# A change to a kernel

A Trainium2 kernel in raw Bass for eight cores. Each change is traced through the code before it is run; then its result is given, and at the end why.

## The inputs

From the reference program:

~~~python
D_MODEL = 1024
BATCH = 8
SEQ = 4096
DEPTH = 2
DEC_BATCH = 8
DEC_SEQ = 32
PAST_LEN = 4096
CHUNK = 64
N_EVEN = (DEPTH + 1) // 2
N_ODD = DEPTH // 2
POOL_GROUPS = 4
POOL_WINDOWS = (2, 4, 8, 16)
POOL_WIDTH = D_MODEL // 2
POOL_GROUP_DIM = POOL_WIDTH // POOL_GROUPS
POOL_HIST = max(POOL_WINDOWS) - 1
ATT_WIDTH = D_MODEL // 2
ATT_HEADS = 8
ATT_HEAD_DIM = ATT_WIDTH // ATT_HEADS
LEFT_CHUNKS = 8
BAND = LEFT_CHUNKS * CHUNK
REL_CLIP = 128
ML_WIDTH = D_MODEL
ML_HEADS = 4
ML_HEAD_DIM = ML_WIDTH // ML_HEADS
EVEN_IN = 2 * POOL_WIDTH + 4 * ATT_WIDTH
ODD_IN = 5 * ML_WIDTH + 2 * ML_HEADS
RMS_EPS = 1e-6
LN_EPS = 1e-6
def setup_inputs(seed: int = 0) -> dict:
    key = jax.random.key(seed)
    ks = jax.random.split(key, 20)
    nrm = jax.random.normal
    f32 = jnp.float32
    cache_rows = min(BAND, PAST_LEN)
    b_i = 0.1 * nrm(ks[16], (N_ODD, ML_HEADS), f32)
    b_f = jnp.linspace(3.0, 6.0, ML_HEADS, dtype=f32)[None, :] + 0.1 * nrm(ks[17], (N_ODD, ML_HEADS), f32)
    return {
        "x_prompt": nrm(ks[0], (BATCH, SEQ, D_MODEL), f32),
        "x_sample": nrm(ks[1], (DEC_BATCH, DEC_SEQ, D_MODEL), f32),
        "cache_pool": nrm(ks[2], (N_EVEN, DEC_BATCH, POOL_HIST, POOL_WIDTH), f32),
        "cache_k": nrm(ks[3], (N_EVEN, DEC_BATCH, cache_rows, ATT_HEADS, ATT_HEAD_DIM), f32),
        "cache_v": nrm(ks[4], (N_EVEN, DEC_BATCH, cache_rows, ATT_HEADS, ATT_HEAD_DIM), f32),
        "state_C": 0.05 * nrm(ks[5], (N_ODD, DEC_BATCH, ML_HEADS, ML_HEAD_DIM, ML_HEAD_DIM), f32),
        "state_n": 0.5 * jnp.abs(nrm(ks[6], (N_ODD, DEC_BATCH, ML_HEADS, ML_HEAD_DIM), f32)),
        "state_m": nrm(ks[7], (N_ODD, DEC_BATCH, ML_HEADS), f32),
        "norm_pre": 1.0 + 0.05 * nrm(ks[8], (DEPTH, D_MODEL), f32),
        "norm_post": 1.0 + 0.05 * nrm(ks[9], (DEPTH, D_MODEL), f32),
        "w_in_even": nrm(ks[10], (N_EVEN, D_MODEL, EVEN_IN), f32) * D_MODEL ** -0.5,
        "w_pool_mix": nrm(ks[11], (N_EVEN, POOL_GROUPS, POOL_GROUP_DIM, POOL_GROUP_DIM), f32) * POOL_GROUP_DIM ** -0.5,
        "pool_scale": 1.0 + 0.1 * nrm(ks[12], (N_EVEN, POOL_WIDTH), f32),
        "rel_bias": 0.5 * nrm(ks[13], (N_EVEN, ATT_HEADS, 2 * REL_CLIP + 1), f32),
        "w_out_even": nrm(ks[14], (N_EVEN, POOL_WIDTH + ATT_WIDTH, D_MODEL), f32) * (POOL_WIDTH + ATT_WIDTH) ** -0.5,
        "w_in_odd": nrm(ks[15], (N_ODD, D_MODEL, ODD_IN), f32) * D_MODEL ** -0.5,
        "b_gate_odd": jnp.concatenate([b_i, b_f], axis=-1),
        "mlstm_norm": 1.0 + 0.05 * nrm(ks[18], (N_ODD, ML_WIDTH), f32),
        "w_out_odd": nrm(ks[19], (N_ODD, ML_WIDTH, D_MODEL), f32) * ML_WIDTH ** -0.5,
    }
~~~

## The kernel

This version passes the check below. Parts that the changes do not touch are left out, as marked.

~~~python
import numpy as np
from contextlib import ExitStack
import concourse.bass as bass
import concourse.mybir as mybir
from concourse.bass_utils import run_bass_kernel_spmd
F32 = mybir.dt.float32
BF16 = mybir.dt.bfloat16
ALU = mybir.AluOpType
AF = mybir.ActivationFunctionType
AX = mybir.AxisListType
D = 1024
T = 4096
NS = 32
NMT = 8
NCH = 32
POOLW = (2, 4, 8, 16)
EPS = 1e-6
class Sig:
    def __init__(self, nc, stack, name, marks, by=1):
        self.name = name
        self.sem = stack.enter_context(nc.semaphore("s_" + name))
        self.marks = marks
        self.by = by
        self.n = 0
        self.layer = 0
# ... lines 26 to 30 left out
    def tick(self, *key):
        self.n += self.by
        self.marks[self.flat(key)] = self.n
        return self.sem, self.by
    def at(self, *key):
        if "second" not in self.marks:
            return self.sem, 1
        return self.sem, self.marks[self.flat(key)]
    def now(self):
        return self.sem, self.n
# ... lines 41 to 44 left out
    def wait_ge(self, sem, value):
        if self.met.get(sem.name, 0) < value:
            self.met[sem.name] = value
            self.e.wait_ge(sem, value)
class Banks:
    def __init__(self, marks, ring, layer=0):
        self.marks = marks
        self.layer = layer
        self.size = ring
        self.area = {}
        self.before = {}
# ... lines 56 to 58 left out
        self.before[key] = [self.held[a] for a in areas if a in self.held]
        for a in areas:
            self.held[a] = key
        self.area[key] = areas
    def ring(self, key):
# ... lines 64 to 76 stand in the diff
    "a_sq", "a_h", "a_bank", "a_tanh", "a_exp", "a_e4", "a_post", "a_kT", "a_m", "a_C", "a_hc", "a_ctr",
    "v_const", "v_e4", "v_hT", "v_V", "v_gate", "v_pool", "v_mix", "v_PT", "v_nrm", "v_att", "v_y",
    "v_m", "v_wv", "v_S", "v_st", "v_C", "v_out", "v_oT", "v_sg",
# ... lines 80 to 86 stand in the diff
W0_COL = {"u": 0, "q": 512, "k": 1024, "V": 1536, "gp": 2048, "ga": 2560}
GROUPS = (((0, 0, 4),), ((-1, 0, 4),), ((-2, 0, 3), (3, 3, 4)), ((-3, 0, 2), (2, 2, 4)), ((-4, 0, 1), (1, 1, 4)))
# ... lines 89 to 93 left out
def l0_order(banks):
    order = []
# ... lines 96 to 98 left out
    def after(n, *s):
        later.append([n, s])
# ... lines 101 to 106 left out
    def dense(item):
        kind = item[0]
        if kind == "call":
            order.extend(s for s in item[1:] if s[0] != "ld" or s[1] < 4 * NMT)
            return
        banks.ring(item)
        order.append(item)
# ... lines 114 to 121 stand in the diff
        return {"hT": 0.45, "mix": 0.25, "call": 0.0, "pool_p": 0.2}.get(item[0], 1.73)
    def in_proj(m):
        items = []
        for j in range(4):
            items.append(("V", m, j))
            if m == NMT - 1:
                items.append(("kt", m, j))
        for kind in ("k", "u", "q", "gp", "ga"):
            for c in range(3 if kind == "ga" else 4):
# ... lines 131 to 154 stand in the diff
                items.append(("out", g, 1))
# ... lines 156 to 164 stand in the diff
        step("sq", g)
        step("h", g)
        step("ld", g + 2)
    for g in (2, 3):
        step("sq", g)
    pending = []
    for r in range(-1, NMT):
        items = round_items(r)
        groups = groups_of(r) if r >= 0 else []
        total = sum(cost(i) for i in items)
        done = 0.0
        spread = len(groups) if r + 1 < NMT else 8
        for n, (hp, j) in enumerate(groups):
            banks.fill(("S", r, hp, j), "S")
            step("qk", r, hp, j)
# ... lines 180 to 191 stand in the diff
            dense(items.pop(0))
    while pending:
        pv(banks, order, *pending.pop(0))
    for item in round_items(NMT):
        dense(item)
    while later:
        passed()
    sample_order(banks, order)
    return order
def pv(banks, order, m, hp, j):
    if j == 0:
        banks.fill(("nd", m, hp), "nd")
    order.append(("pv", m, hp, j))
    if j == 4:
        order.append(("norm", m, hp))
def sample_order(banks, order):
# ... lines 208 to 213 left out
    banks.ring(("s_cpool",))
    order.append(("s_cpool",))
    for kind in ("u", "q", "k", "gp", "ga"):
# ... lines 217 to 222 stand in the diff
    banks.ring(("s_mix",))
    order.append(("s_mix",))
    for hp in range(4):
        banks.fill(("S", "s", hp, 0), "S")
        banks.fill(("nd", "s", hp), "nd")
        order.append(("s_att", hp))
# ... lines 229 to 235 stand in the diff
def rows_of(c):
    return NS if c == "s" else 128
# ... lines 238 to 241 left out
def l1_order(banks):
    order = []
# ... lines 244 to 250 left out
    def after(n, s):
        later.append([n, s])
    def put(s):
        kind = s[0]
        if kind in ("hT", "kT", "outT", "ctr", "cin"):
            banks.ring(s)
        elif kind in ("q", "gate", "k", "v", "o", "z", "out") and s not in banks.area:
            lead(s)
        elif kind in ("S", "gT"):
# ... lines 260 to 265 left out
        if kind in ("q", "gate", "k", "v", "o", "z", "out"):
# ... lines 267 to 287 left out
    def dense(c):
        r = tile_of(c)
        new = tile_chunks(r)[0] == c
        items = [("gate", r)] if new else []
        items += [("k", c, 0), ("k", c, 1), ("o", c, 0), ("z", c, 0), ("o", c, 1), ("z", c, 1), ("v", c, 0), ("v", c, 1)]
        if new:
            items += [("q", r, fc) for fc in range(8)]
        return items
# ... lines 296 to 376 left out
def build_nc(marks):
    nc = bass.Bass("TRN2", target_bir_lowering=False)
    def din(name, shape):
        return nc.dram_tensor(name, shape, F32, kind="ExternalInput").ap()
    def dout(name, shape):
        return nc.dram_tensor(name, shape, F32, kind="ExternalOutput").ap()
# ... lines 383 to 390 left out
    gpre = din("gpre", [128, 2, 8])
    gpost = din("gpost", [128, 2, D])
# ... lines 393 to 395 left out
    pscale = din("pscale", [128, 4])
# ... lines 397 to 399 left out
    corr = din("corr", [128, 4, 16])
    ident = din("ident", [128, 128])
# ... lines 402 to 420 left out
    x1d = nc.dram_tensor("x1d", [T, D], F32, kind="Internal").ap()
    x1sd = nc.dram_tensor("x1sd", [NS, D], F32, kind="Internal").ap()
    with ExitStack() as st:
        S = {n: Sig(nc, st, n, marks) for n in SIGNALS}
# ... lines 425 to 432 left out
        with ExitStack() as st0:
            def sb0(name, shape, dt=F32):
                return st0.enter_context(nc.sbuf_tensor(name, shape, dt))
# ... lines 436 to 438 left out
            E4 = sb0("E4", [128, 8, 4, 128], BF16)
            kR = sb0("kR", [128, 4, 12, 128], BF16)
            Vr = sb0("Vr", [128, 12, 512], BF16)
            qT = sb0("qT", [128, 2, 4, 512], BF16)
            xr = sb0("xr", [128, 2, D])
            h = sb0("h", [128, 2, D], BF16)
            hT = sb0("hT", [128, 8, 512], BF16)
            uT = sb0("uT", [128, 4, 528])
            gpT = sb0("gpT", [128, 4, 512], BF16)
            gaT = sb0("gaT", [128, 4, 512], BF16)
            pooledT = sb0("pooledT", [128, 4, 512], BF16)
            tA = sb0("tA", [128, 2, 528])
            tB = sb0("tB", [128, 2, 528])
            mixedT = sb0("mixedT", [128, 9, 512], BF16)
            ex = sb0("ex", [128, 3, 2, 512], BF16)
            tg = sb0("tg", [128, 2, 512])
            rr = sb0("rr", [128, 512])
            ysb = sb0("ysb", [128, D])
            xq = sb0("xq", [128, 2, D])
            junk = sb0("junk", [128, D], BF16)
            identf = sb0("identf", [128, 128])
            identb = sb0("identb", [128, 128], BF16)
            gpre_t = sb0("gpre_t", [128, 2, 8])
            gpost_t = sb0("gpost_t", [128, D])
            wmixb = sb0("wmixb", [128, 4, 128], BF16)
            pscale_t = sb0("pscale_t", [128, 4])
            corr_t = sb0("corr_t", [128, 4, 16])
            twos = sb0("twos", [128, 64], BF16)
            nhalf = sb0("nhalf", [128, 1])
            nb = sb0("nb", [128, 8, 2])
# ... lines 469 to 471 left out
            prs = sb0("prs", [128, 2, 2])
            ostg = tA[:, :, 0:512]
            biasf = xq[:].rearrange("p a (h d q) -> p (a h) d q", d=2, q=128)
            maskf = ysb[:, 0:256].rearrange("p (d q) -> p d q", d=2)
            hTs = tg[:, 0, 0:128].bitcast(BF16).rearrange("p (k t) -> p k t", k=8)
            uTs = tg[:, 0, 128:320].rearrange("p (g t) -> p g t", g=4)
            qTs = tg[:, 0, 320:384].bitcast(BF16).rearrange("p (g t) -> p g t", g=4)
            kTs = tg[:, 0, 384:448].bitcast(BF16).rearrange("p (g t) -> p g t", g=4)
            tgs = tg[:, 1, 0:256].rearrange("p (k g t) -> p k g t", k=2, g=4)
# ... lines 481 to 488 left out
            B = Banks(marks, 4)
            order = l0_order(B)
            gs_all = [(m, hp, j) for m in range(NMT) for hp, j in groups_of(m)]
            ex_slot = {k: n % 3 for n, k in enumerate(gs_all)}
            ex_prev = {k: gs_all[n - 3] if n >= 3 else None for n, k in enumerate(gs_all)}
            def bank(key):
                return pD[:, B.area[key][0], :]
            def att_chunk(m, hp):
                return 4 + hp if hp or m % 2 == 0 else 8
            def w_of(kind):
                return S["d_w" + {"kt": "k", "ut": "u"}.get(kind, kind)].at(0)
            def pe0(e):
                q = Seq(e)
                def need_free(key):
                    for sv in B.free(key, S):
# ... lines 504 to 529 left out
                for s in order:
# ... lines 531 to 587 left out
                    elif kind == "out" and s[1] != "s":
                        g, hf = s[1:]
# ... lines 590 to 654 left out
            def act0(e):
                q = Seq(e)
                def from_bank(key, out, src):
                    q.wait_ge(*S["pe_bank"].at(key))
                    e.copy(out=out, in_=src).then_inc(*S["a_bank"].tick(key))
                    B.emptied(key, S["a_bank"], *key)
                def square_out(key, nt, par):
                    q.wait_ge(*S["pe_out"].at(key))
                    q.wait_ge(*S["a_sq"].now())
# ... lines 664 to 675 stand in the diff
                        q.wait_ge(*S["a_sq"].now())
                        q.wait_ge(*S["a_post"].now())
                        e.activation(out=junk[:], in_=xr[:, g % 2, :], func=AF.Square, scale=1.0 / 32.0, accum_out=ms[:, g:g + 1]).then_inc(*S["a_sq"].tick(g))
                    elif kind == "h":
                        g = s[1]
                        q.wait_ge(*S["g_rs"].at(g))
                        if g >= 2:
                            q.wait_ge(*S["pe_hT"].at("hT", g - 2))
# ... lines 684 to 742 left out
                    elif kind == "kTc":
                        q.wait_ge(*S["pe_hT"].at(s))
                        src = bank(s).bitcast(BF16).rearrange("p (k t) -> p k t", k=8)[:, 0:4, :]
# ... lines 746 to 749 left out
                    elif kind == "s_feat":
                        src = bank(s)[:, 0:4 * NS].rearrange("p (c t) -> p c t", c=4)
# ... lines 752 to 764 left out
                    elif kind == "s_att":
# ... lines 766 to 770 left out
                        e.activation(out=ex[0:NS, hp % 2, :, 4 * NS:5 * NS], in_=pS[0:NS, :, 4 * NS:5 * NS], func=AF.Exp,
                                     scale=0.125).then_inc(*S["a_exp"].tick("s", hp))
# ... lines 773 to 778 left out
            def tanh_before(s, n):
                return tanhs[tanh_at[s] - n] if tanh_at[s] >= n else None
# ... lines 781 to 787 stand in the diff
                        q.wait_ge(*S["pe_bank"].at("mix", NMT - 1, 3))
                    elif m:
                        q.wait_ge(*S["pe_bank"].at("mix", m - 1, 3))
                    if m == NMT - 1:
                        q.wait_ge(*S["d_o0"].at("v", 3))
                        q.wait_ge(*S["d_o1"].at("k", 3))
# ... lines 794 to 821 stand in the diff
                    q.wait_ge(*S["v_nrm"].now())
                    e.tensor_tensor(out=r, in0=r, in1=gate, op=ALU.mult).then_inc(*S["v_nrm"].tick("rg", m, hp))
                    q.wait_ge(*S["v_nrm"].now())
                    if m == "s" and hp == 0:
                        q.wait_ge(*S["pe_out"].at("out", 4 * NMT - 1, 1))
                    elif m != "s" and m:
# ... lines 828 to 853 stand in the diff
                    if s[0] == "gp":
                        if m:
                            q.wait_ge(*S["v_mix"].at(m - 1, 3))
                        out = gpT[:, c, :]
                    else:
                        if m:
                            q.wait_ge(*S["v_nrm"].at("rg", m - 1, c))
                        out = gaT[:, c, :]
                    e.scalar_tensor_tensor(out=out, in0=tg[:, tanh_slot(s), :], scalar=1.0, in1=bank(s), op0=ALU.add,
                                           op1=ALU.mult).then_inc(*S["v_gate"].tick(s))
                    B.emptied(s, S["v_gate"], *s)
                def hT_out(key, out, nt, *ev):
                    q.wait_ge(*S["pe_hT"].at(key))
                    src = bank(key).bitcast(BF16).rearrange("p (k t) -> p k t", k=8)[:, :, 0:nt]
                    e.tensor_tensor(out=out, in0=src, in1=gpre_t[:, 0, :].unsqueeze(2).to_broadcast([128, 8, nt]), op=ALU.mult).then_inc(*S["v_hT"].tick(*ev))
                    B.emptied(key, S["v_hT"], *ev)
# ... lines 870 to 877 stand in the diff
                        q.wait_ge(*S["v_e4"].now())
                    if kind == "hT":
                        g = s[1]
                        hT_out(s, hT[:, :, (g % 4) * 128:(g % 4 + 1) * 128], 128, g)
                    elif kind == "V":
# ... lines 883 to 886 left out
                        e.tensor_copy(out=Vr[:, (4 * m + j) % 12, :], in_=bank(s)).then_inc(*S["v_V"].tick(s))
                        if m < NMT - 1:
# ... lines 889 to 896 stand in the diff
                        q.wait_ge(*S["pe_bank"].at(key))
                        q.wait_ge(*S["v_gate"].at("gp", m, 3))
                        if m:
                            q.wait_ge(*S["pe_out"].at("out", 4 * m - 1, 1))
                        e.scalar_tensor_tensor(out=mixedT[:, g, :], in0=bank(key), scalar=pscale_t[:, g:g + 1], in1=gpT[:, g, :], op0=ALU.mult,
                                               op1=ALU.mult).then_inc(*S["v_mix"].tick(m, g))
                        B.emptied(key, S["v_mix"], m, g)
                    elif kind == "qk":
# ... lines 905 to 911 left out
                        else:
                            i0, i1, d0 = TABLED[j]
                            lo = max(i0, parts(m, j)[0][1])
                            x = ex[:, b, :, lo * 128:i1 * 128].rearrange("p h (i t) -> p h i t", t=128)
                            t = E4[:, h0:h0 + 2, d0 + lo - i0:d0 + i1 - i0, :]
                        e.tensor_tensor(out=x, in0=x, in1=t, op=ALU.mult).then_inc(*S["v_PT"].tick(s[1:]))
                    elif kind == "norm":
# ... lines 919 to 926 stand in the diff
                        q.wait_ge(*S["a_tanh"].at(s))
                        src = bank(s)[:, 0:4 * NS].rearrange("p (c t) -> p c t", c=4)
                        e.scalar_tensor_tensor(out=(gpT if s[1] == "gp" else gaT)[:, :, 0:NS], in0=tgs[:, 0 if s[1] == "gp" else 1, :, :], scalar=1.0, in1=src,
                                               op0=ALU.add, op1=ALU.mult).then_inc(*S["v_gate"].tick(s))
                        B.emptied(s, S["v_gate"], *s)
                    elif kind == "s_tok" and s[1] == "V":
                        q.wait_ge(*S["pe_bank"].at(s))
# ... lines 934 to 940 stand in the diff
                        q.wait_ge(*S["pe_out"].at("out", 4 * NMT - 1, 1))
                        for g in range(4):
                            i = e.scalar_tensor_tensor(out=mixedT[:, g, 0:NS], in0=bank(s)[:, g * NS:(g + 1) * NS], scalar=pscale_t[:, g:g + 1],
# ... lines 944 to 958 left out
            def pool0(e):
                q = Seq(e)
                def sums(m, ut, n):
# ... lines 962 to 964 left out
                    for g in (2, 3):
                        w = POOLW[g]
                        last = ut[:, g, :]
                        base, lo, k, i = 16 - (w - 1), -(w - 1), 1, 0
# ... lines 969 to 972 left out
                        while k < w:
                            lo = lo + k
                            cnt = n - lo
                            hi = base + k
# ... lines 977 to 979 left out
                            last, base, k, i = tB[:, i % 2, :], 0, 2 * k, i + 1
                def rstd(g, nt, col):
                    q.wait_ge(*S["a_sq"].at(g))
                    e.tensor_scalar(out=ms[0:nt, col:col + 1], in0=ms[0:nt, col:col + 1], scalar1=EPS, scalar2=None, op0=ALU.add).then_inc(*S["g_rs"].tick("eps", g))
                    q.wait_ge(*S["g_rs"].now())
                    e.tensor_tensor(out=rs[0:nt, col:col + 1], in0=ms[0:nt, col:col + 1], in1=nhalf[0:nt, :], op=ALU.pow).then_inc(*S["g_rs"].tick(g))
                def post(g, nt, par):
                    q.wait_ge(*S["a_post"].at("out", g, 1))
                    q.wait_ge(*S["g_prs"].now())
                    e.tensor_tensor(out=prs[0:nt, par, 0:1], in0=pms[0:nt, par, 0:1], in1=pms[0:nt, par, 1:2], op=ALU.add).then_inc(*S["g_prs"].tick("sum", g))
                    q.wait_ge(*S["g_prs"].now())
# ... lines 991 to 998 stand in the diff
                e.memset(nhalf[:], -0.5).then_inc(*S["g_set"].tick("nhalf"))
                for kind in ("V", "k", "u", "q", "gp", "ga"):
                    co = W0_COL[kind]
                    e.dma_start(out=W0[:, :, co:co + 512], in_=w0in[:, :, co:co + 512]).then_inc(*S["d_w" + kind].tick(0))
                    if kind == "V":
                        e.memset(uT[:, :, 0:16], 0.0).then_inc(*S["g_set"].tick("uT"))
                        e.memset(twos[:], 2.0).then_inc(*S["g_set"].tick("twos"))
                e.dma_start(out=W0[:, :, 3072:4096], in_=w0out).then_inc(*S["d_wout"].tick(0))
                e.dma_start(out=wmixb[:], in_=wmix).then_inc(*S["d_wmix"].tick(0))
                for s in order:
                    if s[0] == "sq":
                        rstd(s[1], 128, s[1])
                    elif s[0] == "pool":
                        sums(s[1], uT, 512)
                    elif s[0] == "hist":
                        m = s[1]
# ... lines 1015 to 1025 stand in the diff
                        q.wait_ge(*S["pe_pv"].at(NMT - 2, 3, 4))
                        e.dma_start(out=Vr[:, 8:12, :], in_=cv.rearrange("(b p) f -> p b f", p=128)).then_inc(*S["d_cv"].tick(0))
# ... lines 1028 to 1036 stand in the diff
                started = False
                for s in order:
                    kind = s[0]
                    if kind == "ld":
                        g = s[1]
                        if g >= 2:
                            q.wait_ge(*S["a_h"].at(g - 2))
# ... lines 1044 to 1053 stand in the diff
                            e.dma_start(out=biasf[:, 4 * p:4 * p + 4, :, :], in_=biasT[:, 4 * p:4 * p + 4, 0:2, :]).then_inc(*S["d_bias"].tick(p))
                    elif kind == "V" and s[1] == NMT - 1:
                        j = s[2]
                        q.wait_ge(*S["a_bank"].at(s))
                        e.dma_start(out=o_v_p[j * 128:(j + 1) * 128, :], in_=ostg[:, 0, :]).then_inc(*S["d_o0"].tick("v", j))
                    elif kind == "kt":
                        j = s[2]
                        q.wait_ge(*S["a_bank"].at(s))
                        e.dma_start(out=o_k_p[j * 128:(j + 1) * 128, :], in_=ostg[:, 1, :]).then_inc(*S["d_o1"].tick("k", j))
                    elif kind == "pool_p":
                        q.wait_ge(*S["a_bank"].at(s))
                        e.dma_start(out=o_pool_p, in_=ostg[0:15, 0, :]).then_inc(*S["d_o0"].tick("pool_p"))
                    elif kind == "xq":
                        g = s[1]
                        if g >= 2:
                            q.wait_ge(*S["d_y%d" % (g % 2)].at(g - 2))
# ... lines 1070 to 1076 stand in the diff
                    elif kind == "s_x":
                        e.dma_start(out=xr[0:NS, 0, :], in_=xs).then_inc(*S["d_x0"].tick("s"))
                        q.wait_ge(*S["d_y0"].at(4 * NMT - 2))
                        q.wait_ge(*S["d_y1"].at(4 * NMT - 1))
                        e.dma_start(out=biasS_sb, in_=biasS.rearrange("p h d q -> p (h d q)")).then_inc(*S["d_bias"].tick("s"))
                        q.wait_ge(*S["d_o0"].at("pool_p"))
                        e.dma_start(out=ostg[0:15, 0, :], in_=cpool).then_inc(*S["d_o0"].tick("cpool"))
                    elif kind == "s_tok":
                        which = s[1]
                        q.wait_ge(*S["a_bank"].at(s))
                        if which == "ut":
                            e.dma_start(out=o_pool_s, in_=ostg[17:32, 0, :]).then_inc(*S["d_o0"].tick("pool_s"))
                        elif which == "kt":
# ... lines 1090 to 1096 stand in the diff
            with nc.Block() as block:
# ... lines 1098 to 1103 left out
        with ExitStack() as st1:
# ... lines 1105 to 1110 left out
            xr = sb1("xr1", [128, 2, D])
            h = sb1("h1", [128, 2, D], BF16)
            hT = sb1("hT1", [128, 8, 512], BF16)
# ... lines 1114 to 1126 left out
            xq = sb1("xq1", [128, 2, D])
            ysb = sb1("ysb1", [128, D])
            junk = sb1("junk1", [128, D], BF16)
            gpost_t = sb1("gpost1_t", [128, D])
            identf = sb1("identf1", [128, 128])
            identb = sb1("identb1", [128, 128], BF16)
            tri_t = sb1("tri_t", [128, 128])
            gpre_t = sb1("gpre1_t", [128, 2, 8])
# ... lines 1135 to 1149 left out
            prs = sb1("prs1", [128, 2, 2])
# ... lines 1151 to 1430 left out
                e.tensor_copy(out=identb[:], in_=identf[:]).then_inc(*S["v_const"].tick("identb1"))
                q.wait_ge(*S["d_c1"].at("consts"))
                e.tensor_scalar(out=bgc[0:4, :], in0=bgc[0:4, :], scalar1=-1.0, scalar2=None, op0=ALU.mult).then_inc(*S["v_const"].tick("nbf"))
                e.tensor_scalar(out=gml_t[:], in0=gml_t[:], scalar1=0.25, scalar2=None, op0=ALU.mult).then_inc(*S["v_const"].tick("gml"))
# ... lines 1435 to 1647 left out
                        e.tensor_tensor(out=a, in0=pms[0:nt, sl2(c), 0:1], in1=pms[0:nt, sl2(c), 1:2], op=ALU.add).then_inc(*S["g_prs"].tick("sum1", c))
                        q.wait_ge(*S["g_prs"].now())
                        e.tensor_scalar(out=a, in0=a, scalar1=EPS, scalar2=None, op0=ALU.add).then_inc(*S["g_prs"].tick("eps1", c))
                        q.wait_ge(*S["g_prs"].now())
                        e.tensor_tensor(out=b, in0=a, in1=nhalf[0:nt, :], op=ALU.pow).then_inc(*S["g_prs"].tick("l1", c))
# ... lines 1653 to 1655 left out
                        e.tensor_tensor(out=x, in0=ysb[0:nt, :], in1=x, op=ALU.add).then_inc(*S["g_res"].tick("l1", c))
# ... lines 1657 to 1735 left out
    corr = np.ones((128, 4, 16), np.float32)
# ... lines 1737 to 1748 left out
        marks = {}
# ... lines 1750 to 1753 left out
    biasT, mask5, biasS, corr = _host_consts(f(rel_bias))
# ... lines 1755 to 1782 left out
    pool_p = gather("pool_p", (15, 512))[None]
# ... lines 1784 to 1789 left out
~~~

## The check

Each version is built for the chip and then run in the instruction-level simulator with its race detector on. The run must end, and the outputs must be finite and agree with the reference within bounds. A version can fail by a data race, a semaphore race, a deadlock, NaN or inf, wrong values, a read of memory that it has not written, or a refusal by the build. The simulator fills memory that was never written with NaN and refuses most reads of bytes that still belong to an earlier tile. The race detector takes semaphore waits and drains, with what follows from them, as order. Queue order serves between TensorE's matmuls and transposes, except in the row-tile case below; on another engine it does not order a compute instruction's write after an earlier compute instruction's read, whatever the distance. It also counts as data races, when nothing orders them, two engines on one PSUM bank and 32-partition quadrant, reads included; two matmuls from different row tiles of one tiling mode into one bank and quadrant; and two Pool instructions in which different Q7 cores both read or both write the same 16 partitions, the cores being counted from each operand's start partition. A wait on an engine's compute instruction covers its earlier compute instructions. Most reads of SBUF or PSUM bytes last written under another tensor's name are refused, padding included.

## Change 1, to the kernel above

~~~diff
--- before.py
+++ after.py
@@ -64,13 +64,12 @@
         self.fill(key, self.n % self.size)
         self.n += 1
     def emptied(self, key, sig, *event):
-        self.marks[("emptied", self.layer, key)] = (sig.name,) + event
+        self.marks.setdefault(("emptied", self.layer, key), {})[sig.name] = event
     def free(self, key, sigs):
         out = []
         for k in self.before[key]:
-            ev = self.marks.get(("emptied", self.layer, k))
-            if ev is not None:
-                out.append(sigs[ev[0]].at(*ev[1:]))
+            for name, event in self.marks.get(("emptied", self.layer, k), {}).items():
+                out.append(sigs[name].at(*event))
         return out
 SIGNALS = (
     "pe_hT", "pe_bank", "pe_S", "pe_pv", "pe_out", "pe_kT", "pe_ro", "pe_upd", "pe_outT",
@@ -80,7 +79,7 @@
     "g_set", "g_rs", "g_sum", "g_u", "g_res", "g_prs", "g_ln", "g_zero",
 )
 LOADS = (
-    "d_const", "d_x0", "d_x1", "d_xq0", "d_xq1", "d_y0", "d_y1", "d_o0", "d_o1", "d_bias", "d_mask", "d_small", "d_wmix",
+    "d_ident", "d_gpre", "d_const", "d_x0", "d_x1", "d_xq0", "d_xq1", "d_y0", "d_y1", "d_o0", "d_o1", "d_bias", "d_mask", "d_small", "d_wmix",
     "d_wV", "d_wk", "d_wu", "d_wq", "d_wgp", "d_wga", "d_wout", "d_ck", "d_cv", "d_x1s",
     "d_c1", "d_x10", "d_x11", "d_ctr0", "d_ctr1", "d_n", "d_w1g", "d_w1k", "d_w1o", "d_w1z", "d_w1v", "d_w1q", "d_w1out",
 )
@@ -114,8 +113,10 @@
         passed()
         if kind in ("gp", "ga"):
             after(1, "gate", *item)
-        elif kind == "out" and item[2] == 1:
-            after(1, "post", item[1])
+        elif kind == "out":
+            after(1, "y", *item[1:])
+            if item[2] == 1:
+                after(1, "rms", item[1])
         elif kind == "mix":
             after(1, "mixed", item[1], item[2])
     def cost(item):
@@ -131,24 +132,36 @@
                 items.append((kind, m, c))
             if kind == "u":
                 items.append(("call", ("pool", m)))
-                items.append(("pool_p", m, 0) if m == NMT - 1 else ("call", ("hist", m)))
+                if m == NMT - 1:
+                    items.append(("pool_p", m, 0))
         if m + 1 < NMT:
             g = 4 * (m + 1)
             for at, what in ((4, (("sq", g),)), (6, (("sq", g + 1),)), (9, (("h", g), ("ld", g + 2))), (12, (("h", g + 1), ("ld", g + 3))),
                              (17, (("sq", g + 2),)), (20, (("sq", g + 3),))):
                 items.insert(at, ("call",) + what)
         return items
+    def spread_pool(m, items):
+        at = items.index(("call", ("pool", m))) + 1
+        for g in range(4):
+            at += 1
+            items.insert(at, ("call", ("pooled", m, g)) + ((("hist", m),) if g == 3 and m < NMT - 1 else ()))
+            at += 1
     def round_items(r):
         items = []
         if 0 <= r < NMT:
             items.append(("ga", r, 3))
-        for j in range(4):
-            if r + 1 < NMT:
-                g = 4 * (r + 1) + j
-                items.append(("hT", g))
-                if j < 2:
-                    items.append(("call", ("h", g + 2), ("ld", g + 4)))
-            if r >= 1:
+        new = in_proj(r + 1) if r + 1 < NMT else []
+        if new:
+            spread_pool(r + 1, new)
+        g0 = 4 * (r + 1)
+        if new:
+            n = 4 if r + 1 == NMT - 1 else 2
+            first, new = new[:n], new[n:]
+            items.extend([("hT", g0), ("call", ("h", g0 + 2), ("ld", g0 + 4)), ("hT", g0 + 1), ("call", ("h", g0 + 3), ("ld", g0 + 5))])
+            items.extend(first)
+            items.extend([("hT", g0 + 2), ("hT", g0 + 3)])
+        if r >= 1:
+            for j in range(4):
                 g = 4 * (r - 1) + j
                 items.append(("call", ("xq", g)))
                 items.append(("out", g, 0))
@@ -156,9 +169,7 @@
         if 0 <= r < NMT:
             for g in range(4):
                 items.append(("mix", r, g))
-        if r + 1 < NMT:
-            items.extend(in_proj(r + 1))
-        return items
+        return items + new
     for g in (0, 1):
         step("ld", g)
     for g in (0, 1):
@@ -180,12 +191,10 @@
             if n == 0:
                 done += cost(items[0])
                 dense(items.pop(0))
-                if pending:
-                    pv(banks, order, *pending.pop(0))
             while items and done < total * (n + 1) / spread - 0.2:
                 done += cost(items[0])
                 dense(items.pop(0))
-            if pending:
+            if len(pending) == 2:
                 pv(banks, order, *pending.pop(0))
             pending.append((r, hp, j))
         while items:
@@ -217,6 +226,8 @@
         banks.ring(("s_feat", kind))
         order.append(("s_feat", kind))
     order.append(("s_pool",))
+    for g in range(4):
+        order.append(("s_pooled", g))
     for kind in ("ut", "kt", "V"):
         banks.ring(("s_tok", kind))
         order.append(("s_tok", kind))
@@ -229,7 +240,8 @@
     for hf in range(2):
         banks.ring(("out", "s", hf))
         order.append(("out", "s", hf))
-    order.append(("post", "s"))
+        order.append(("y", "s", hf))
+    order.append(("rms", "s"))
 CHUNKS = ["s"] + list(range(NCH))
 def tile_of(c):
     return "s" if c == "s" else c // 4
@@ -664,12 +676,15 @@
                     q.wait_ge(*S["a_post"].now())
                     e.activation(out=junk[0:nt, 0:512], in_=bank(key)[0:nt, :], func=AF.Square, scale=1.0 / 32.0,
                                  accum_out=pms[0:nt, par, key[2]:key[2] + 1]).then_inc(*S["a_post"].tick(key))
-                q.wait_ge(*S["v_e4"].at("nb"))
-                for hh in range(8):
-                    q.wait_ge(*S["d_bias"].at(1))
-                    e.activation(out=E4[:, hh, 1:3, :], in_=biasf[:, hh, :, :], func=AF.Exp, bias=nb[:, hh, 0:1], scale=1.0).then_inc(*S["a_e4"].tick(hh))
+                e4_done = False
                 for s in order:
                     kind = s[0]
+                    if kind == "gp" and not e4_done:
+                        e4_done = True
+                        q.wait_ge(*S["v_e4"].at("nb"))
+                        q.wait_ge(*S["d_bias"].at(1))
+                        for hh in range(8):
+                            e.activation(out=E4[:, hh, 1:3, :], in_=biasf[:, hh, :, :], func=AF.Exp, bias=nb[:, hh, 0:1], scale=1.0).then_inc(*S["a_e4"].tick(hh))
                     if kind == "sq":
                         g = s[1]
                         q.wait_ge(*S["d_x%d" % (g % 2)].at(g))
@@ -781,7 +796,7 @@
             biasS_sb = xq[:].rearrange("p a f -> p (a f)")[:, 0:1280]
             def dve0(e):
                 q = Seq(e)
-                def pool(m, ut, n, first):
+                def pool(m):
                     q.wait_ge(*(S["a_bank"].at("u", m, 3) if m != "s" else S["a_bank"].at("s_feat", "u")))
                     if m == "s":
                         q.wait_ge(*S["a_bank"].at("s_cpool"))
@@ -794,28 +809,28 @@
                     elif m == "s":
                         q.wait_ge(*S["d_o0"].at("pool_p"))
                         q.wait_ge(*S["pe_bank"].at("s_cpool"))
-                    for g, w in enumerate(POOLW):
-                        last = ut[:, g, :]
-                        if g < 2:
-                            base, lo, k, i = 16 - (w - 1), -(w - 1), 1, 0
-                            while k < w:
-                                lo = lo + k
-                                cnt = n - lo
-                                hi = base + k
-                                q.wait_ge(*S["v_pool"].now())
-                                e.tensor_tensor(out=tA[:, i % 2, 0:cnt], in0=last[:, hi:hi + cnt], in1=last[:, hi - k:hi - k + cnt],
-                                                op=ALU.add).then_inc(*S["v_pool"].tick("sum", m, g, i))
-                                last, base, k, i = tA[:, i % 2, :], 0, 2 * k, i + 1
+                def pooled(m, g, ut, n, first):
+                    w = POOLW[g]
+                    last = ut[:, g, :]
+                    if g < 2:
+                        base, lo, k, i = 16 - (w - 1), -(w - 1), 1, 0
+                        while k < w:
+                            lo = lo + k
+                            cnt = n - lo
+                            hi = base + k
                             q.wait_ge(*S["v_pool"].now())
-                        else:
-                            q.wait_ge(*S["g_sum"].at(m, g))
-                            last = tB[:, 0 if g == 2 else 1, :]
-                        if first:
-                            q.wait_ge(*S["d_const"].at(5))
-                            e.tensor_tensor(out=last[:, 0:16], in0=last[:, 0:16], in1=corr_t[:, g, :], op=ALU.mult).then_inc(*S["v_pool"].tick("corr", m, g))
-                            q.wait_ge(*S["v_pool"].now())
-                        e.scalar_tensor_tensor(out=pooledT[:, g, 0:n], in0=last[:, 0:n], scalar=1.0 / w, in1=ut[:, g, 16:16 + n], op0=ALU.mult,
-                                               op1=ALU.subtract).then_inc(*S["v_pool"].tick(m, g))
+                            e.tensor_tensor(out=tA[:, i % 2, 0:cnt], in0=last[:, hi:hi + cnt], in1=last[:, hi - k:hi - k + cnt],
+                                            op=ALU.add).then_inc(*S["v_pool"].tick("sum", m, g, i))
+                            last, base, k, i = tA[:, i % 2, :], 0, 2 * k, i + 1
+                        q.wait_ge(*S["v_pool"].now())
+                    else:
+                        q.wait_ge(*S["g_sum"].at(m, g))
+                        last = tB[:, 0 if g == 2 else 1, :]
+                    if first:
+                        e.tensor_tensor(out=last[:, 0:16], in0=last[:, 0:16], in1=corr_t[:, g, :], op=ALU.mult).then_inc(*S["v_pool"].tick("corr", m, g))
+                        q.wait_ge(*S["v_pool"].now())
+                    e.scalar_tensor_tensor(out=pooledT[:, g, 0:n], in0=last[:, 0:n], scalar=1.0 / w, in1=ut[:, g, 16:16 + n], op0=ALU.mult,
+                                           op1=ALU.subtract).then_inc(*S["v_pool"].tick(m, g))
                 def norm(m, hp, n, r, gate, out, key):
                     q.wait_ge(*S["pe_pv"].at(*key))
                     e.reciprocal(out=r, in_=pDn[:, 0:n]).then_inc(*S["v_nrm"].tick("rc", m, hp))
@@ -828,26 +843,27 @@
                         q.wait_ge(*S["pe_out"].at("out", 4 * m - 1, 1) if hp else S["pe_out"].at("out", 4 * m - 5, 1) if m >= 2 else S["v_nrm"].now())
                     e.tensor_tensor(out=out, in0=pN[:, 0:n], in1=r, op=ALU.mult).then_inc(*S["v_att"].tick(m, hp))
                     B.emptied(("nd", m, hp), S["v_att"], m, hp)
-                def post(g, nt, par):
-                    q.wait_ge(*S["g_prs"].at(g))
+                def y(g, hf, nt):
+                    key = ("out", g, hf)
+                    q.wait_ge(*S["a_post"].at(key))
                     if g == "s":
                         q.wait_ge(*S["g_res"].at(4 * NMT - 1))
                     elif g:
                         q.wait_ge(*S["g_res"].at(g - 1))
-                    for hf in range(2):
-                        key = ("out", g, hf)
-                        e.scalar_tensor_tensor(out=ysb[0:nt, hf * 512:(hf + 1) * 512], in0=bank(key)[0:nt, :], scalar=prs[0:nt, par, 1:2],
-                                               in1=gpost_t[0:nt, hf * 512:(hf + 1) * 512], op0=ALU.mult, op1=ALU.mult).then_inc(*S["v_y"].tick(g, hf))
-                        B.emptied(key, S["v_y"], g, hf)
-                q.wait_ge(*S["d_const"].at(0))
+                    e.tensor_tensor(out=ysb[0:nt, hf * 512:(hf + 1) * 512], in0=bank(key)[0:nt, :], in1=gpost_t[0:nt, hf * 512:(hf + 1) * 512],
+                                    op=ALU.mult).then_inc(*S["v_y"].tick(g, hf))
+                    B.emptied(key, S["v_y"], g, hf)
+                q.wait_ge(*S["d_ident"].at(0))
                 e.tensor_copy(out=identb[:], in_=identf[:]).then_inc(*S["v_const"].tick("identb"))
-                q.wait_ge(*S["d_small"].at(0))
-                e.tensor_scalar(out=nb[:], in0=nb[:], scalar1=-1.0, scalar2=None, op0=ALU.mult).then_inc(*S["v_e4"].tick("nb"))
-                q.wait_ge(*S["d_const"].at(5))
-                e.tensor_scalar(out=pscale_t[:], in0=pscale_t[:], scalar1=0.5, scalar2=None, op0=ALU.mult).then_inc(*S["v_const"].tick("pscale"))
-                q.wait_ge(*S["d_mask"].at(0))
-                for d in (0, 3):
-                    e.tensor_copy(out=E4[:, :, d, :], in_=maskf[:, 1, :].unsqueeze(1).to_broadcast([128, 8, 128])).then_inc(*S["v_e4"].tick("mask", d))
+                q.wait_ge(*S["d_gpre"].at(0))
+                def tables():
+                    q.wait_ge(*S["d_const"].at("all"))
+                    e.tensor_scalar(out=pscale_t[:], in0=pscale_t[:], scalar1=0.5, scalar2=None, op0=ALU.mult).then_inc(*S["v_const"].tick("pscale"))
+                    q.wait_ge(*S["d_small"].at(0))
+                    e.tensor_scalar(out=nb[:], in0=nb[:], scalar1=-1.0, scalar2=None, op0=ALU.mult).then_inc(*S["v_e4"].tick("nb"))
+                    q.wait_ge(*S["d_mask"].at(0))
+                    for d in (0, 3):
+                        e.tensor_copy(out=E4[:, :, d, :], in_=maskf[:, 1, :].unsqueeze(1).to_broadcast([128, 8, 128])).then_inc(*S["v_e4"].tick("mask", d))
                 def gate(s):
                     m, c = s[1:]
                     q.wait_ge(*S["a_tanh"].at(s))
@@ -870,8 +886,11 @@
                 e4_done = False
                 for s in order:
                     kind = s[0]
-                    if kind == "qk" and not e4_done:
+                    if s == ("pooled", 0, 0):
+                        tables()
+                    elif kind == "qk" and not e4_done:
                         e4_done = True
+                        q.wait_ge(*S["v_const"].now())
                         q.wait_ge(*S["a_e4"].at(7))
                         e.tensor_tensor(out=E4[:, :, 1, :], in0=E4[:, :, 1, :], in1=maskf[:, 0, :].unsqueeze(1).to_broadcast([128, 8, 128]),
                                         op=ALU.mult).then_inc(*S["v_e4"].tick("d0"))
@@ -889,8 +908,10 @@
                             B.emptied(s, S["v_V"], *s)
                     elif kind == "gate":
                         gate(s[1:])
-                    elif kind == "pool":
-                        pool(s[1], uT, 512, s[1] == 0)
+                    elif kind == "pooled":
+                        if s[2] == 0:
+                            pool(s[1])
+                        pooled(s[1], s[2], uT, 512, s[1] == 0)
                     elif kind == "mixed":
                         m, g = s[1:]
                         key = ("mix", m, g)
@@ -919,8 +940,8 @@
                         m, hp = s[1:]
                         q.wait_ge(*S["v_gate"].at("ga", m, hp))
                         norm(m, hp, 512, rr[:, :], gaT[:, hp, :], mixedT[:, att_chunk(m, hp), :], (m, hp, 4))
-                    elif kind == "post":
-                        post(s[1], 128 if s[1] != "s" else NS, s[1] % 2 if s[1] != "s" else 0)
+                    elif kind == "y":
+                        y(s[1], s[2], 128 if s[1] != "s" else NS)
                     elif kind == "s_hT":
                         hT_out(s, hTs[:, :, :], NS, "s")
                     elif kind == "s_feat" and s[1] in ("gp", "ga"):
@@ -934,7 +955,9 @@
                         q.wait_ge(*S["v_pool"].now())
                         e.tensor_copy(out=Vs, in_=bank(s)[0:NS, :]).then_inc(*S["v_V"].tick("s"))
                     elif kind == "s_pool":
-                        pool("s", uTs, NS, False)
+                        pool("s")
+                    elif kind == "s_pooled":
+                        pooled("s", s[1], uTs, NS, False)
                     elif kind == "s_mix":
                         q.wait_ge(*S["pe_bank"].at(s))
                         q.wait_ge(*S["v_gate"].at("s_feat", "gp"))
@@ -991,8 +1014,11 @@
                     e.tensor_scalar(out=prs[0:nt, par, 0:1], in0=prs[0:nt, par, 0:1], scalar1=EPS, scalar2=None, op0=ALU.add).then_inc(*S["g_prs"].tick("eps", g))
                     q.wait_ge(*S["g_prs"].now())
                     e.tensor_tensor(out=prs[0:nt, par, 1:2], in0=prs[0:nt, par, 0:1], in1=nhalf[0:nt, :], op=ALU.pow).then_inc(*S["g_prs"].tick(g))
-                def residual(g, nt, x):
+                def residual(g, nt, par, x):
                     q.wait_ge(*S["v_y"].at(g, 1))
+                    q.wait_ge(*S["g_prs"].now())
+                    e.tensor_scalar(out=ysb[0:nt, :], in0=ysb[0:nt, :], scalar1=prs[0:nt, par, 1:2], scalar2=None, op0=ALU.mult).then_inc(*S["g_res"].tick("scale", g))
+                    q.wait_ge(*S["g_res"].now())
                     e.tensor_tensor(out=x, in0=ysb[0:nt, :], in1=x, op=ALU.add).then_inc(*S["g_res"].tick(g))
                 def load_w(name, dst, cols):
                     e.dma_start(out=W0[:, :, cols], in_=dst).then_inc(*S[name].tick(0))
@@ -1015,11 +1041,11 @@
                         q.wait_ge(*S["v_pool"].at(m, 3))
                         q.wait_ge(*S["g_sum"].now())
                         e.tensor_copy(out=uT[:, :, 1:16], in_=uT[:, :, 513:528]).then_inc(*S["g_u"].tick(m))
-                    elif s[0] == "post" and s[1] != "s":
+                    elif s[0] == "rms" and s[1] != "s":
                         g = s[1]
                         post(g, 128, g % 2)
                         q.wait_ge(*S["d_xq%d" % (g % 2)].at(g))
-                        residual(g, 128, xq[:, g % 2, :])
+                        residual(g, 128, g % 2, xq[:, g % 2, :])
                     elif s[0] == "s_x":
                         q.wait_ge(*S["a_h"].at(4 * NMT - 1))
                         e.dma_start(out=ckb, in_=ck.rearrange("(b p) f -> p b f", p=128)).then_inc(*S["d_ck"].tick(0))
@@ -1028,9 +1054,9 @@
                         rstd("s", NS, 32)
                     elif s[0] == "s_pool":
                         sums("s", uTs, NS)
-                    elif s[0] == "post":
+                    elif s[0] == "rms":
                         post("s", NS, 0)
-                        residual("s", NS, xr[0:NS, 0, :])
+                        residual("s", NS, 0, xr[0:NS, 0, :])
                 fence(q, 0)
             def sp0(e):
                 q = Seq(e)
@@ -1044,10 +1070,10 @@
                         e.dma_start(out=xr[:, g % 2, :], in_=xp[g * 128:(g + 1) * 128, :]).then_inc(*S["d_x%d" % (g % 2)].tick(g))
                     if kind == "sq" and not started:
                         started = True
-                        e.dma_start(out=identf[:], in_=ident).then_inc(*S["d_const"].tick(0))
-                        for n, (dst, src) in enumerate(((gpre_t[:], gpre), (gpost_t[:], gpost[:, 0, :]), (pscale_t[:], pscale), (corr_t[:], corr))):
-                            q.wait_ge(*S["d_const"].now())
-                            e.dma_start(out=dst, in_=src).then_inc(*S["d_const"].tick(n + 2))
+                        e.dma_start(out=identf[:], in_=ident).then_inc(*S["d_ident"].tick(0))
+                        e.dma_start(out=gpre_t[:], in_=gpre).then_inc(*S["d_gpre"].tick(0))
+                        for dst, src in ((pscale_t[:], pscale), (corr_t[:], corr), (gpost_t[:], gpost[:, 0, :])):
+                            e.dma_start(out=dst, in_=src).then_inc(*S["d_const"].tick("all"))
                         e.dma_start(out=nb[:], in_=biasT[:, :, 2, 0:2]).then_inc(*S["d_small"].tick(0))
                         e.dma_start(out=maskf, in_=mask5[:, 0:5:4, :]).then_inc(*S["d_mask"].tick(0))
                         for p in range(2):
@@ -1070,7 +1096,7 @@
                         else:
                             q.wait_ge(*S["a_e4"].at(7))
                         e.dma_start(out=xq[:, g % 2, :], in_=xp[g * 128:(g + 1) * 128, :]).then_inc(*S["d_xq%d" % (g % 2)].tick(g))
-                    elif kind == "post" and s[1] != "s":
+                    elif kind == "rms" and s[1] != "s":
                         g = s[1]
                         q.wait_ge(*S["g_res"].at(g))
                         e.dma_start(out=x1d[g * 128:(g + 1) * 128, :], in_=xq[:, g % 2, :]).then_inc(*S["d_y%d" % (g % 2)].tick(g))
@@ -1090,7 +1116,7 @@
                             e.dma_start(out=o_k_s, in_=ostg[0:NS, 1, :]).then_inc(*S["d_o1"].tick("k_s"))
                         else:
                             e.dma_start(out=o_v_s, in_=ostg[0:NS, 0, :]).then_inc(*S["d_o0"].tick("v_s"))
-                    elif kind == "post":
+                    elif kind == "rms":
                         q.wait_ge(*S["g_res"].at("s"))
                         e.dma_start(out=x1sd, in_=xr[0:NS, 0, :]).then_inc(*S["d_x1s"].tick("out"))
                 fence(q, 0)
~~~

### Trace

1. Hunks in diff order.
   - `Banks.emptied`/`free`: one event per signal is kept per bank key, and all of them are waited on.
   - `LOADS`: `d_ident` and `d_gpre` are added.
   - `dense`: `out` schedules `y` per half and `rms`; `post` disappears.
   - `in_proj`/`spread_pool`: `pooled` calls are placed among the q items, with `hist` beside `pooled(m,3)`.
   - `round_items`: the first 2 (or 4) V/kt items go among the hT items, then outs, mixes and the rest.
   - Main loop: the `pv` pop at `n == 0` is removed, and `pv` now runs only when `len(pending) == 2`.
   - `sample_order`: `s_pooled`, `y` and `rms`.
   - act0: the E4 exponentials move to the first `gp`.
   - dve0: `pool` is split into `pool`/`pooled`, `y` replaces `post`, and `tables()` runs at `("pooled",0,0)`.
   - pool0: `residual` scales `ysb` in place by `prs`.
   - sp0: the constant loads are regrouped, and `post` becomes `rms`.

2. `emptied`/`free`. A key marked by two signals now yields two waits. `y` waits `S["a_post"].at(key)` before its own PSUM read, then marks the bank with `v_y`, so ACT and VectorE do not meet in that bank and the next fill follows both. Closed.

3. Constants. Three DMAs tick `("all")`, and the mark ends at 48. Only the full value is waited on in the printed lines, in `tables()`, so unordered increments cannot satisfy it early. `gpre_t` is behind `d_gpre`, `identf` behind `d_ident`, and `gpost_t`, `corr_t` and `pscale_t` behind `all`. The waits in the left-out lines cannot be checked.

4. E4 tables. For m=0 the list after insertion and spreading runs pool, sq6, pooled0, q0, pooled1, q1, pooled2, sq7, pooled3+hist, q2, ..., gp. `tables()` therefore stands before the first `gp`, and ACT's wait on `v_e4` "nb" looks backward in the order. `xq` is loaded only after `a_e4.at(7)`. `maskf` lies in `ysb`. The VectorE mask products are followed by `q.wait_ge(*S["v_e4"].now())`, so the first `y` write comes after those reads.

5. `y` and `residual`. `y(g)` waits `g_res.at(g-1)`, the last Pool access of `ysb`. The scaling waits `v_y.at(g, 1)` and `g_prs.now()`, and the add waits `g_res.now()`. `prs[0:nt, par, 1:2]` is a per-partition fp32 scalar in SBUF on Pool with matching start partitions, which is legal. `prs` reuse two tiles later is closed by that same `g_res.now()`.

6. `pms` reuse. `square_out(g)` writes `pms[:, g % 2, ...]`, and Pool's sum for g-2 reads it. Before the change, the bank freed by `v_y` implied `g_prs`. Now `v_y(g-2, 0)` waits only `a_post` and `g_res(g-3)`. With consecutive outs on a four-bank ring, out(30,0) follows v_y(28,0), which does not cover sum(28). Is there another wait? `square_out` prints only `pe_out`, `a_sq` and `a_post`. Its caller is left out and could hold a `g_prs` wait. Possible data race, not settled.

7. The new V placement. hT(g0), hT(g0+1), V0, V1, hT(g0+2), hT(g0+3): V0 and V1 need only the first two token tiles. For m=7 the first four items are V0, kt0, V1, kt1. PE's V wait is left out, so nothing is concluded.

8. `ex` slots under the longer lag. At group n, `pv(n-2)` is popped after `qk n`, so `pv(n-3)` already stands before `qk n`. The three slots suffice.

9. What did the removed `n == 0` pop protect? The `out` items of round r read `mixedT` for m=r-1, whose last attention chunk is written by `norm` after the last `pv` of round r-1. Each group now pops only at length 2 and then appends, so every round with groups ends with two pending entries, the second being the last `j == 4` group, whose `norm` is still unplaced.

10. Middle round (r=3). Cost: ga 1.73, four hT 1.80, eight outs 13.84, four mixes 1.00, four V 6.92, and 19 remaining projections 32.87, total 58.16. Taking 20 groups (five j for four head pairs), a share is 2.908.
    - n=0, limit 2.708: ga 1.73, hT 2.18, hT 2.63, V0 4.36; pop the first pending `pv`.
    - n=1, limit 5.616: V1 6.09; pop the second `pv`, then `norm`.
    - n=2: the remaining hT items, then outs.

    The outs follow `norm`, so this round is safe.

11. Last round with groups (r=7). `new` is empty, so items are ga(7,3), then xq(24), out(24,0), out(24,1), ..., then four mixes. Total 1.73 + 13.84 + 1.00 = 16.57. `spread` is 8 because `r + 1 < NMT` is false, so the n=0 limit is 16.57/8 - 0.2 = 1.871.
    - `if n == 0` places ga(7,3), and done becomes 1.73.
    - 1.73 < 1.871, so the `while` runs: xq(24) costs 0, then out(24,0) is placed and done becomes 3.46.
    - Only then does `if len(pending) == 2` place the first pending `pv` of m=6. The `j == 4` entry and its `norm` come a group later.

12. Can PE still run out(24,0)? It projects `mixedT` of m=6, including the chunk from the pending `norm`. That `norm` waits `S["pe_pv"].at(*key)` with key (m, hp, 4), a matmul issued on PE after out(24,0). PE walks `for s in order`, and its queue starts and completes MATMULs in program order, as the Trainium skill's TensorE page states. PE's own wait for `v_att` is in the left-out lines, but the data needs it. With it, PE waits on VectorE while VectorE waits on a later PE instruction: a cycle. The old pop placed the single pending `pv` and its `norm` right after ga(7,3), before any out.

13. Remaining places. For m=7 the order has pool_p before pooled0. By the same cost sums (total 65.28, share 3.264) no `qk` falls between pool_p and pooled1, but one falls before pooled2. An ACT wait there on the last pooled step would also cycle; that line is left out.

14. Weighing. Step 11 follows from printed arithmetic and holds on every schedule: out(24,0) stands ahead of the `pv` that its own input needs. The `pms` race of step 6 depends on an unseen caller. The forecast is that the run stops in round 7, with PE and VectorE waiting on each other.

Verdict before the run: it deadlocks (chance of passing: 5 in 100).

### Result

The version deadlocked.

~~~text
DeadlockException: Deadlock detected!
simulate(): machine quiescent with 5 timeline(s) still parked — deadlock:
  Core 0: DVE waits for an instruction of its own.
  Core 0: DVE is stuck at I-6410 (EventSemaphore, just before kernel.py:878): s_v_nrm (Sem129) is 6 and must be >= 8. DVE I-6422 (Reciprocal, kernel.py:836) would add 1, but comes 12 instructions after this wait, on the same engine; 65 more instructions would add to it.
  Core 0: SP is stuck at I-8292 (EventSemaphore, just before kernel.py:1102): s_g_res (Sem144) is 0 and must be >= 2. PL I-7608 (TensorScalarPtr, kernel.py:1020) would add 1, but comes 9 instructions after I-7599, where PL is stuck; 98 more instructions would add to it.
  Core 0: PL is stuck at I-7599 (EventSemaphore, just before kernel.py:1012): s_a_post (Sem115) is 0 and must be >= 2. ACT I-5080 (Activation, kernel.py:677) would add 1, but comes 5 instructions after I-5075, where ACT is stuck; 131 more instructions would add to it.
  Core 0: ACT is stuck at I-5075 (EventSemaphore, just before kernel.py:743): s_pe_S (Sem102) is 18 and must be >= 19. PE I-754 (Matmult, kernel.py:578) would add 1, but comes 19 instructions after I-735, where PE is stuck; 183 more instructions would add to it.
  Core 0: PE is stuck at I-735 (EventSemaphore, just before kernel.py:533): s_v_hT (Sem123) is 9 and must be >= 10. DVE I-6413 (TensorTensor, kernel.py:884) would add 1, but comes 3 instructions after I-6410, where DVE is stuck; 56 more instructions would add to it.
~~~

## Trying a fix

DVE stands before line 878 with s_v_nrm at 6, needing 8. Each norm adds 2 (rc, rg), so 8 is rg(0,3), which the gate of ga(1,3) awaits before writing gaT. Round 1 begins with pv(0,3,3), pv(0,3,4) pending. ga(1,3) and hT(8) are placed at n=0; hT(8) releases that gate, while norm(0,3) follows only at n=1. Removing the n == 0 pop set this off. PE's wait for s_v_hT 10 on I-6413 and the other waits trail behind. The repair needs both pending pv and the norm before the next dense item; draining there also serves out(24,0). Two further places: pool_p now precedes pooled(7,0..3), likely cycling if ACT awaits the last; and v_y no longer orders Pool's pms sum before ACT's rewrite two tiles later.

~~~diff
--- before.py
+++ after.py
@@ -133,6 +133,4 @@
             if kind == "u":
                 items.append(("call", ("pool", m)))
-                if m == NMT - 1:
-                    items.append(("pool_p", m, 0))
         if m + 1 < NMT:
             g = 4 * (m + 1)
@@ -147,4 +145,6 @@
             items.insert(at, ("call", ("pooled", m, g)) + ((("hist", m),) if g == 3 and m < NMT - 1 else ()))
             at += 1
+        if m == NMT - 1:
+            items.insert(at, ("pool_p", m, 0))
     def round_items(r):
         items = []
@@ -192,4 +192,6 @@
                 done += cost(items[0])
                 dense(items.pop(0))
+                while pending:
+                    pv(banks, order, *pending.pop(0))
             while items and done < total * (n + 1) / spread - 0.2:
                 done += cost(items[0])
@@ -673,4 +675,7 @@
                 def square_out(key, nt, par):
                     q.wait_ge(*S["pe_out"].at(key))
+                    tile = 4 * NMT if key[1] == "s" else key[1]
+                    if tile >= 2:
+                        q.wait_ge(*S["g_prs"].at("sum", tile - 2))
                     q.wait_ge(*S["a_sq"].now())
                     q.wait_ge(*S["a_post"].now())
~~~

Draining after ga(r,3) places norm(r-1,3) before its gate and before every out that reads its chunk; later groups keep the lag of two. pool_p follows pooled(7,3), and its DMA still precedes the sample's use of tA. The added ACT wait names a sum whose rms step stands earlier in the order, so it should close no cycle. Left-out waits that assume the old placement remain the main risk, since this deadlock hid everything after round 1. Chance of passing: 72 in 100.

The patched version passed the check.

The pass confirms that draining after ga(r,3) removes the cycle. It gives up the longer lag at each round's start: both pending `pv` are placed there and the lag of two builds again. The pool_p move guessed at a left-out ACT line. Neither it nor the `g_prs` wait was run alone, so neither is shown to be needed. The patched version was not run on a chip.

## Why change 1 failed

Deciding rule: an in-order queue cannot pass a wait whose increment stands behind it. The message shows this, and the Trainium skill's PSUM page calls VectorE's queue strict FIFO. Before the change one entry was pending, and the pop straight after ga(1,3) placed norm(0,3) before hT(8), whose placing releases the gate. A chip would hang too (not run).

The trace in hindsight. The outcome was right by a cause other than the reported one. Step 9 found the lost pop, but steps 11 and 12 followed it to out(24,0) in round 7.

Step 10 is false: "The outs follow `norm`, so this round is safe." Its own order puts ga, hT, hT, V0 before the first pop, so gate(ga,3,3) precedes norm(2,3), on which it waits.

Step 14 is false: "the run stops in round 7, with PE and VectorE waiting on each other". It stops in round 1, VectorE on itself.

The round-7 arithmetic (16.57, limit 1.871) recounts correctly. That cycle was never reached and rests on an unseen PE wait; the drain in the patched version closes it as well. Step 6's `pms` doubt is not settled by the results; the patched version adds the `g_prs` "sum" wait. Step 13's unseen ACT line stays open, with pool_p moved.

To carry over. When a change to an issue order delays a producer, check every consumer already placed early, buffer-reuse waits on the same in-order engine included, in the first round where the delay applies and not only in the last.
